# A change to a kernel

A Trainium2 kernel in Tile for eight cores. Each change is traced through the code before it is run; then its result is given, and at the end why.

## The inputs

From the reference program:

~~~python
D_MODEL = 1024
BATCH = 1
SEQ = 128
DEPTH = 2
DEC_BATCH = 1
DEC_SEQ = 1024
PAST_LEN = 256
GRID_W = 64
N_MIXERS = 2
N_HYENA = (DEPTH + 1) // 2
N_MLA = DEPTH // 2
EPS = 1e-6
HY_WIDTH = D_MODEL
SHORT_CONV = 3
FILTER_BANDS = 16
FILTER_EMB = 1 + 2 * FILTER_BANDS
FILTER_HIDDEN = 64
FAST_DECAY_PCT = 0.3
SLOW_DECAY_PCT = 1.5
DECAY_TARGET = 1e-2
N_HEADS = 16
Q_LORA = 384
KV_LORA = 256
QK_NOPE = 64
QK_ROPE = 32
V_HEAD = 64
ROPE_THETA = 10000.0
Q_BLOCK = 128
MLA_IN = Q_LORA + KV_LORA + QK_ROPE + N_HEADS * V_HEAD
kernel_name = 'hybrid_hyena_mla_diffusion_step'
_drawn_inputs = setup_float32
def setup_float32(seed: int = 0) -> dict:
    key = jax.random.key(0)
    ks = iter(jax.random.split(key, 40))
    f32 = jnp.float32
    def nrm(shape, s=1.0):
        return jax.random.normal(next(ks), shape, f32) * s
    D = D_MODEL
    return {
        'x_prompt': nrm((BATCH, SEQ, D)),
        'x_sample': nrm((DEC_BATCH, DEC_SEQ, D)),
        'cache_ckv': nrm((DEC_BATCH, N_MLA, PAST_LEN, KV_LORA)),
        'cache_kpe': nrm((DEC_BATCH, N_MLA, PAST_LEN, QK_ROPE)),
        'c': nrm((DEC_BATCH, D)),
        'c_ctx': nrm((D,)),
        'norm_w': 1.0 + nrm((DEPTH, D), 0.02),
        'ada_w': nrm((DEPTH, D, 3 * D), 0.5 * D ** -0.5),
        'ada_b': nrm((DEPTH, 3 * D), 0.02),
        'hy_w_in': nrm((N_HYENA, D, 4 * HY_WIDTH), D ** -0.5),
        'hy_conv_w': nrm((N_HYENA, SHORT_CONV, 3 * HY_WIDTH), 0.5),
        'hy_conv_b': nrm((N_HYENA, 3 * HY_WIDTH), 0.02),
        'hy_f_w1': nrm((N_HYENA, FILTER_EMB, FILTER_HIDDEN), FILTER_EMB ** -0.5),
        'hy_f_b1': nrm((N_HYENA, FILTER_HIDDEN), 0.02),
        'hy_f_freq': 1.0 + nrm((N_HYENA, FILTER_HIDDEN), 0.1),
        'hy_f_w2': nrm((N_HYENA, FILTER_HIDDEN, FILTER_HIDDEN), FILTER_HIDDEN ** -0.5),
        'hy_f_b2': nrm((N_HYENA, FILTER_HIDDEN), 0.02),
        'hy_f_w3': nrm((N_HYENA, FILTER_HIDDEN, 2 * HY_WIDTH), FILTER_HIDDEN ** -0.5),
        'hy_f_bias': nrm((N_HYENA, HY_WIDTH), 0.1),
        'hy_w_out': nrm((N_HYENA, HY_WIDTH, D), HY_WIDTH ** -0.5),
        'mla_w_in': nrm((N_MLA, D, MLA_IN), D ** -0.5),
        'mla_q_norm': 1.0 + nrm((N_MLA, Q_LORA), 0.02),
        'mla_w_qb': nrm((N_MLA, Q_LORA, N_HEADS * (QK_NOPE + QK_ROPE)), Q_LORA ** -0.5),
        'mla_kv_norm': 1.0 + nrm((N_MLA, KV_LORA), 0.02),
        'mla_w_kvb': nrm((N_MLA, KV_LORA, N_HEADS * (QK_NOPE + V_HEAD)), KV_LORA ** -0.5),
        'mla_w_o': nrm((N_MLA, N_HEADS * V_HEAD, D), (N_HEADS * V_HEAD) ** -0.5),
        'final_norm': 1.0 + nrm((D,), 0.02),
    }
def setup_float32(seed=0):
    import zlib
    import numpy as np
    out = dict(_drawn_inputs(seed))
    spreads = {}
    factors = {'cache_ckv': 8.0,
     'cache_kpe': 8.0,
     'norm_w': 2.977,
     'hy_conv_b': 8.0,
     'hy_f_b1': 8.0,
     'hy_f_freq': 8.0,
     'hy_f_b2': 8.0,
     'hy_f_bias': 3.347,
     'mla_q_norm': 8.0,
     'mla_kv_norm': 7.321,
     'final_norm': 7.588}
    for name, (base, spread) in spreads.items():
        noise = np.random.default_rng([zlib.crc32(name.encode()), seed]).standard_normal(out[name].shape)
        drawn = base * np.exp(spread * noise) if base else spread * noise
        out[name] = __import__('jax').numpy.asarray(drawn.astype(out[name].dtype))
    for name, factor in factors.items():
        out[name] = (out[name] * factor).astype(out[name].dtype)
    return out
def setup_inputs():
    return {k: jnp.asarray(v).astype(jnp.bfloat16) for k, v in setup_float32(0).items()}
~~~

## The kernel

This version passes the check below. Parts that the changes do not touch are left out, as marked.

~~~python
import math
import ml_dtypes
import numpy as np
import concourse.bass as bass
from concourse import mybir
from concourse.kernels.custom_comms.operand import get_peer_info
from concourse.libnrt import PhysicalAddress, logical_to_physical_core_id
from concourse.kernels.custom_comms.mesh import tile_mesh_allgather_device, tile_mesh_alltoall_device
AF = mybir.ActivationFunctionType
ALU = mybir.AluOpType
AX = mybir.AxisListType
BF = mybir.dt.bfloat16
H = mybir.dt.float16
F32 = mybir.dt.float32
G8 = [list(range(8))]
EPS = 1e-6
bf16 = ml_dtypes.bfloat16
def input_shard_spec():
    m = ("core_a", "core_b", "hbm")
    return {
        "ada_w": (None, None, m),
        "ada_b": (None, m),
        "hy_f_bias": (None, m),
        "mla_w_qb": (None, None, m),
        "mla_w_kvb": (None, None, m),
    }
def _consts():
# ... lines 28 to 33 left out
    TF = np.stack([np.cos(ang(t, ke)), np.sin(ang(t, kse)), np.cos(ang(t, ko)), np.sin(ang(t, ko))])
    wce = np.where(m == 0, 1.0, 2.0) / 2048.0
    wo = np.full(512, 2.0 / 2048.0)
    TI = np.stack([(TF[0] * wce).T, (TF[1] * wce).T, (TF[2] * wo).T, (TF[3] * wo).T])
    an2 = lambda k: np.pi * np.outer(t, k) / 1024.0
    TH = np.stack([np.cos(an2(ke)), np.sin(an2(ke)), np.cos(an2(ko)), np.sin(an2(ko))])
# ... lines 40 to 46 left out
    P = np.stack(
# ... lines 48 to 62 left out
    P = np.concatenate([P, ex[None]])
# ... lines 64 to 66 left out
    def feats(L):
        f32 = np.float32
        tt = np.linspace(0.0, 1.0, L, dtype=f32)[:, None]
        w = (f32(2.0 * math.pi / L) * np.arange(L, dtype=f32))[:, None]
        bands = np.linspace(1e-4, 15, 16, dtype=f32)[None, :]
        z = np.concatenate([tt, np.cos(bands * w), -np.sin(bands * w)], axis=-1).astype(np.float32)
        return z.T
# ... lines 74 to 99 left out
def kernel(tc, ins, outs):
    nc = tc.nc
    V, S, T, P = nc.vector, nc.scalar, nc.tensor, nc.gpsimd
    C = {k: nc.inline_tensor(v, name="cst" + k) for k, v in _consts().items()}
    pid = nc.partition_id()
    c128 = bass.ds(pid * 128, 128)
    c16 = bass.ds(pid * 16, 16)
    c64a = bass.ds(pid * 64, 64)
    c64b = bass.ds(pid * 64 + 512, 64)
    with tc.sbuf_pool(name="main", bufs=1) as sb:
        def tl(shape, dt, name):
            return sb.tile(shape, dt, name=name)
        s1cm = tc.sbuf_pool(name="ph1", bufs=1)
        s1 = s1cm.__enter__()
        adaw = [s1.tile([128, 8, 384], BF, name="adaw%d" % l) for l in range(2)]
        small = tl([38, 128], BF, "small")
        small2 = tl([17, 128], BF, "small2")
        IB = tl([128, 2, 128], BF, "IB")
        PT = tl([128, 9, 128], H, "PT")
        IH = tl([128, 128], H, "IH")
        win = s1.tile([128, 8, 4, 128], BF, name="win")
        zf = s1.tile([99, 1152], BF, name="zf")
        fw1 = s1.tile([99, 64], BF, name="fw1")
        fw2 = s1.tile([64, 64], BF, name="fw2")
        fw3 = s1.tile([64, 2, 128], BF, name="fw3")
        fv3 = s1.tile([3, 64], BF, name="fv3")
        fb = s1.tile([1, 128], BF, name="fb")
        dec = s1.tile([128, 1152], H, name="dec")
        xoA = s1.tile([80, 1024], BF, name="xoA", tag="xoA")
        xoB = s1.tile([64, 1024], BF, name="xoB", tag="xoB")
# ... lines 130 to 135 left out
        wmi = sb.tile([128, 8, 672], BF, name="wmi", tag="wmi")
        def late_loads():
            for t_ in range(2):
                nc.sync.dma_start(
                    out=coT[64 + 32 * t_ : 96 + 32 * t_], in_=C["CO"][bass.ds(pid, 1), :, t_, :].rearrange("a p t -> (a p) t")
                )
            nc.sync.dma_start(out=wqb[:], in_=ins["mla_w_qb"][0].rearrange("(k p) n -> p k n", p=128))
            nc.sync.dma_start(out=wkv[:], in_=ins["mla_w_kvb"][0].rearrange("(k p) n -> p k n", p=128))
            nc.sync.dma_start(out=cck[:], in_=ins["cache_ckv"][0, 0].rearrange("(a p) d -> p a d", p=128))
            nc.sync.dma_start(out=ckp[:], in_=ins["cache_kpe"][0, 0].rearrange("(a p) d -> p a d", p=128))
        def tab(nm):
            t_ = s1.tile([128, 4, 4, 512], H, name=nm, tag="tab", bufs=2)
            nc.sync.dma_start(out=t_[:], in_=C[nm][:])
            return t_
        E = mybir.EngineType
        man = tc.manual_schedule(engines={E.PE, E.Activation, E.DVE, E.Pool, E.SP})
        man.__enter__()
        nc.sync.dma_start(out=small[0:8, :], in_=ins["c"][0].rearrange("(k p) -> k p", p=128))
        nc.scalar.dma_start(out=IB[:], in_=C["IB"][:])
        nc.sync.dma_start(out=small[8:16, :], in_=ins["c_ctx"][:].rearrange("(k p) -> k p", p=128))
        nc.scalar.dma_start(out=xoA[0:16, :], in_=ins["x_prompt"][0][c16, :])
        nc.sync.dma_start(out=xoA[16:80, :], in_=ins["x_sample"][0][c64a, :])
        nc.scalar.dma_start(out=small[16:22, :], in_=ins["ada_b"][:, :].rearrange("l (k p) -> (l k) p", p=128))
        nc.sync.dma_start(out=adaw[0][:], in_=ins["ada_w"][0].rearrange("(k p) n -> p k n", p=128))
        nc.scalar.dma_start(out=small[22:38, :], in_=ins["norm_w"][:, :].rearrange("l (k p) -> (l k) p", p=128))
        nc.scalar.dma_start(out=IH[:], in_=C["IH"][:])
        nc.sync.dma_start(out=zf[:], in_=C["ZF"][:])
        for j in range(3):
            nc.sync.dma_start(out=fw1[33 * j : 33 * j + 33, :], in_=ins["hy_f_w1"][0])
        nc.scalar.dma_start(out=fv3[0:1, :], in_=ins["hy_f_b1"][:, :])
        nc.scalar.dma_start(out=fv3[1:2, :], in_=ins["hy_f_freq"][:, :])
        nc.scalar.dma_start(out=fv3[2:3, :], in_=ins["hy_f_b2"][:, :])
        nc.scalar.dma_start(out=fw2[:], in_=ins["hy_f_w2"][0])
        nc.sync.dma_start(out=xoB[:], in_=ins["x_sample"][0][c64b, :])
        wsrc = ins["hy_w_in"][0].rearrange("(k p) (b c) -> p k b c", p=128, b=4)
        nc.sync.dma_start(out=win[:, :, 2, :], in_=wsrc[:, :, 2, c128])
        nc.sync.dma_start(out=dec[:], in_=C["DC"][bass.ds(pid, 1)].rearrange("a p t -> (a p) t"))
        identb, ones = IB[:, 0, :], IB[:, 1, :]
        ident = IH[:]
        altc, sgn = PT[:, 8, 0:1], PT[0:1, 8, :]
        rows = {"c": 0, "ab": 16, "nw": 22, "qn": 38, "kn": 41, "cw0": 43, "cw1": 46, "cw2": 49, "cb": 52}
        vecs = tl([128, 55], F32, "vecs")
        vec = lambda key, j=0: vecs[:, rows[key] + j : rows[key] + j + 1]
        epsc = tl([128, 1], F32, "epsc")
        V.memset(epsc[:], EPS)
# ... lines 181 to 187 left out
        A = tl([128, 2, 2, 8], F32, "A")
        rcv = tl([128, 8, 144], H, "rcv")
        snd = tl([128, 8, 144], H, "snd")
        xoT = tl([128, 8, 144], BF, "xoT")
        big = sb.tile([128, 4, 8, 144], H, name="big", tag="big")
        with tc.psum_pool(name="ps1", bufs=8) as ps:
            def pb(shape, dt, name):
                return ps.tile(shape, dt, name=name, tag="b")
            pv = pb([128, 38], BF, "pv")
            T.transpose(pv[:], small[:], identb[0:38, 0:38])
            V.tensor_copy(out=vecs[:, 0:38], in_=pv[:])
            sc = tl([128, 8, 2], H, "sc")
            S.activation(
                sc[:].rearrange("p k c -> p c k"), vecs[:, 0:16].rearrange("p (c k) -> p c k", c=2), AF.Silu
            )
            def ada_mine(l):
                pa = pb([128, 3, 2], F32, "pa")
                for b in range(3):
                    for k in range(8):
                        T.matmul(
                            pa[:, b, :], lhsT=adaw[l][:, k, b * 128 : (b + 1) * 128], rhs=sc[:, k, :],
                            start=(k == 0), stop=(k == 7),
                        )
                am = tl([128, 3, 2], F32, "am%d" % l)
                ab = vecs[:, rows["ab"] + 3 * l : rows["ab"] + 3 * l + 3]
                V.tensor_tensor(out=am[:], in0=pa[:], in1=ab.unsqueeze(2).to_broadcast([128, 3, 2]), op=ALU.add)
                return am
            ag = [tl([128, 8, 6], F32, "ag%d" % l) for l in range(2)]
            def ada_gather(l, am):
                tile_mesh_allgather_device(
                    tc, ag[l][:], am[:].rearrange("p b c -> p (b c)"), "R p f -> S p R f", replica_groups=G8
                )
            def ada_mods(l):
                agv = ag[l][:].rearrange("p r (b c) -> p r b c", b=3)
                for cnd in range(2):
                    V.tensor_copy(
                        out=mods[:, l, cnd, :].rearrange("p (r b) -> p r b", b=3), in_=agv[:, :, :, cnd]
                    )
                    V.scalar_tensor_tensor(
                        out=A[:, l, cnd, :], in0=mods[:, l, cnd, 8:16], scalar=1.0,
                        in1=vecs[:, rows["nw"] + 8 * l : rows["nw"] + 8 * l + 8], op0=ALU.add, op1=ALU.mult,
                    )
            zc = [(0, 512), (512, 512), (1024, 128)]
            ss = tl([128, 4], F32, "ss")
            rr = tl([128, 2], F32, "rr")
            hm = [s1.tile([128, 8, w], H, name="hm%d" % w) for w in (80, 64)]
            hg = [s1.tile([128, 8, 8, w], H, name="hg%d" % w, tag="hg%d" % w) for w in (80, 64)]
            fv = tl([64, 8], F32, "fv")
            M = 12582912.0
            hd = s1.tile([64, 1152], F32, name="hd", tag="fA")
            nn = s1.tile([64, 1152], F32, name="nn", tag="fB")
            hq = s1.tile([64, 2, 1152], H, name="hq", tag="fC")
            h2 = s1.tile([64, 1152], H, name="h2")
            hh = s1.tile([128, 2, 1156], H, name="hh")
            hp = s1.tile([128, 2, 2, 512], H, name="hp")
            nrm = tl([128, 6], F32, "nrm")
            own = ((xoA, 80), (xoB, 64))
            def sq(i):
                src, n_ = own[i]
                jk = s1.tile([128, 1024], BF, name="jk", bufs=1)
                S.activation(
                    jk[0:n_, 0:512], src[:, 0:512], AF.Square, scale=1.0 / 32, accum_out=ss[0:n_, 2 * i : 2 * i + 1]
                )
                jv = s1.tile([80, 512], BF, name="jv", tag="jv")
                V.scalar_tensor_tensor(
                    out=jv[0:n_], in0=src[:, 512:1024], scalar=1.0 / 1024, in1=src[:, 512:1024], op0=ALU.mult,
                    op1=ALU.mult, accum_out=ss[0:n_, 2 * i + 1 : 2 * i + 2],
                )
                P.tensor_scalar(
                    rr[0:n_, i : i + 1], ss[0:n_, 2 * i : 2 * i + 1], ss[0:n_, 2 * i + 1 : 2 * i + 2], EPS,
                    op0=ALU.add, op1=ALU.add,
                )
                P.tensor_tensor(out=rr[0:n_, i : i + 1], in0=rr[0:n_, i : i + 1], in1=mhalf[0:n_], op=ALU.pow)
            def nt(i):
                src, n_ = own[i]
                xh = s1.tile([80, 1024], H, name="xh", tag="xh", bufs=2)
                V.tensor_scalar(xh[0:n_], src[:], rr[0:n_, i : i + 1], None, op0=ALU.mult)
                px = pb([128, 8, 80], H, "px")
                for k in range(8):
                    T.transpose(px[:, k, 0:n_], xh[0:n_, k * 128 : (k + 1) * 128], ident[0:n_, 0:n_])
                V.tensor_copy(out=hm[i][:], in_=px[:, :, 0:n_])
            def xo(i):
                src, n_ = own[i]
                px = pb([128, 8, 80], BF, "px")
                for k in range(8):
                    T.transpose(px[:, k, 0:n_], src[:, k * 128 : (k + 1) * 128], identb[0:n_, 0:n_])
                S.copy(out=xoT[:, :, 80 * i : 80 * i + n_], in_=px[:, :, 0:n_])
            pf = {}
            def L1mm(i):
                o, w = zc[i]
                pf[i] = pb([64, 512], F32, "pf")
                T.matmul(pf[i][:, 0:w], lhsT=fw1[:], rhs=zf[:, o : o + w], start=True, stop=True)
            def L2mm(i):
                o, w = zc[i]
                pf[i] = pb([64, 512], F32, "pf")
                T.matmul(pf[i][:, 0:w], lhsT=fw2[:], rhs=hq[:, 0, o : o + w], start=True, stop=False)
                T.matmul(pf[i][:, 0:w], lhsT=fw2[:], rhs=hq[:, 1, o : o + w], start=False, stop=True)
            def La(i, b):
                o, w = zc[i]
                S.activation(hd[:, o : o + w], pf[i][:, 0:w], AF.Identity, scale=fv[:, 3:4], bias=fv[:, b : b + 1])
            def Lv(i):
                o, w = zc[i]
                V.tensor_scalar(nn[:, o : o + w], hd[:, o : o + w], M, -M, op0=ALU.add, op1=ALU.add)
                V.tensor_tensor(out=hd[:, o : o + w], in0=hd[:, o : o + w], in1=nn[:, o : o + w], op=ALU.subtract)
            def L1s(i):
                o, w = zc[i]
                S.activation(nn[:, o : o + w], hd[:, o : o + w], AF.Sin, scale=6.283185)
                S.activation(hq[:, 0, o : o + w], hd[:, o : o + w], AF.Sin, scale=6.283185)
                V.tensor_tensor(
                    out=hq[:, 1, o : o + w], in0=nn[:, o : o + w], in1=hq[:, 0, o : o + w], op=ALU.subtract
                )
            def L2s(i):
                o, w = zc[i]
                S.activation(h2[:, o : o + w], hd[:, o : o + w], AF.Sin, scale=6.283185)
            def hhmm(h, i):
                o, w = zc[i]
                pf["h", h, i] = pb([128, 512], F32, "pf")
                T.matmul(pf["h", h, i][:, 0:w], lhsT=fw3[:, h, :], rhs=h2[:, o : o + w], start=True, stop=True)
            def hhv(h, i):
                o, w = zc[i]
                oo = o if o < 1024 else 1028
                V.tensor_tensor(out=hh[:, h, oo : oo + w], in0=pf["h", h, i][:, 0:w], in1=dec[:, o : o + w], op=ALU.mult)
            def habs(h):
                jk = s1.tile([128, 1024], BF, name="jk", bufs=1)
                S.activation(jk[:], hh[:, h, 0:1024], AF.Abs, accum_out=nrm[:, h : h + 1])
                jk = s1.tile([128, 1024], BF, name="jk", bufs=1)
                S.activation(jk[:, 0:128], hh[:, h, 1028:1156], AF.Abs, accum_out=nrm[:, 2 + h : 3 + h])
            def hfold(h):
                for j, op in enumerate((ALU.add, ALU.subtract)):
                    V.tensor_tensor(out=hp[:, j, h, :], in0=hh[:, h, 0:512], in1=hh[:, h, 1024:512:-1], op=op)
            f3 = lambda t_: t_[:].rearrange("p r k t -> p r (k t)")
            f2 = lambda t_: t_[:].rearrange("p k t -> p (k t)")
            cccm = tc.collective(replica_groups=G8, shared_outs=[ag[0][:], f3(hg[0]), f3(hg[1])], sems=3)
            cc = cccm.__enter__()
            sq(0), sq(1)
            nt(0)
            am0 = ada_mine(0)
            nt(1)
            pat = "R p f -> S p R f"
            na = cc.remote_dma_broadcast_einops(
                ag[0][:], am0[:].rearrange("p b c -> p (b c)"), remote_sem=cc.sems[0], repeat=pat
            )
            n0 = cc.remote_dma_broadcast_einops(f3(hg[0]), f2(hm[0]), remote_sem=cc.sems[1], repeat=pat)
            n1 = cc.remote_dma_broadcast_einops(f3(hg[1]), f2(hm[1]), remote_sem=cc.sems[2], repeat=pat)
            V.tensor_copy(out=win[0:1, 0, 1, 0:1], in_=hm[1][0:1, 0, 0:1])
            nc.sync.dma_start(out=win[:, :, 1, :], in_=wsrc[:, :, 1, c128])
            nc.sync.dma_start(out=fw3[:], in_=ins["hy_f_w3"][0].rearrange("j (h c) -> j h c", h=2)[:, :, c128])
            nc.sync.dma_start(out=fb[:], in_=ins["hy_f_bias"][:, :])
# ... lines 336 to 343 left out
            for b in (3, 0):
                nc.sync.dma_start(out=win[:, :, b, :], in_=wsrc[:, :, b, c128])
            TH = tab("TH")
            nc.sync.dma_start(out=PT[:], in_=C["PT"][:])
            nc.sync.dma_start(out=adaw[1][:], in_=ins["ada_w"][1].rearrange("(k p) n -> p k n", p=128))
            TF = tab("TF")
# ... lines 350 to 352 left out
            wins = s1.tile([128, 8, 4, 128], H, name="wins")
            def mkwins(sl):
                for k in range(8):
                    V.tensor_scalar(wins[:, k, sl, :], win[:, k, sl, :], A[:, 0, 0, k : k + 1], None, op0=ALU.mult)
            bias = tl([128, 4], F32, "bias")
            def mkbias(bs):
                pbi = pb([128, 2], F32, "pbi")
                for i, b in enumerate(bs):
                    for k in range(8):
                        T.matmul(
                            pbi[:, i : i + 1], lhsT=win[:, k, b, :], rhs=shb[:, k : k + 1], start=(k == 0), stop=(k == 7)
                        )
                for i, b in enumerate(bs):
                    V.tensor_copy(out=bias[:, b : b + 1], in_=pbi[:, i : i + 1])
            u = s1.tile([128, 3, 1156], H, name="u")
            for c0, c1 in ((0, 1), (1025, 1027), (1155, 1156)):
                P.memset(u[:, :, c0:c1], 0.0)
            def pmm(b, i):
                o, w = zc[i]
                pf[b, i] = pb([128, 512], F32, "pf")
                for k in range(8):
                    r_ = hP[:, k, :] if i == 2 else hg[0][:, :, k, 16:80] if i == 0 else hg[1][:, :, k, :]
                    T.matmul(
                        pf[b, i][:, 0:w], lhsT=(wins if o < 1024 else win)[:, k, b, :], rhs=r_,
                        start=(k == 0), stop=(k == 7),
                    )
            def pev(b, i):
                o, w = zc[i]
                kw = dict(bias=bias[:, b : b + 1]) if o < 1024 else {}
                if b == 3:
                    oo = o if o < 1024 else 1026
                    S.activation(sgt[:, oo : oo + w], pf[b, i][:, 0:w], AF.Silu, **kw)
                else:
                    d = u[:, b, (1 + o if o < 1024 else 1027) :][:, 0:w]
                    S.activation(d, pf[b, i][:, 0:w], AF.Identity, **kw)
            def conv(b, out, m):
                S.activation(out, u[:, b, 1:1155], AF.Identity, scale=vec("cw1", b), bias=vec("cb", b))
                for j in (0, 2):
                    V.scalar_tensor_tensor(
                        out=out, in0=u[:, b, j : j + 1154], scalar=vec("cw%d" % j, b), in1=out, op0=ALU.mult, op1=ALU.add
                    )
                if m is not None:
                    V.tensor_tensor(out=m, in0=m, in1=out, op=ALU.mult)
            pfv = pb([64, 4], BF, "pfv")
            T.transpose(pfv[:, 0:3], fv3[:], identb[0:3, 0:3])
            V.tensor_copy(out=fv[:, 0:3], in_=pfv[:, 0:3])
            V.tensor_scalar(fv[:, 3:4], fv[:, 1:2], 1.0 / (2 * math.pi), None, op0=ALU.mult)
            V.tensor_tensor(out=fv[:, 4:5], in0=fv[:, 0:1], in1=fv[:, 3:4], op=ALU.mult)
            V.tensor_tensor(out=fv[:, 5:6], in0=fv[:, 2:3], in1=fv[:, 3:4], op=ALU.mult)
            L1mm(0), L1mm(1), L1mm(2)
            La(0, 4), La(1, 4), La(2, 4), Lv(0), L1s(0), Lv(1), L1s(1), Lv(2), L1s(2)
            xo(0), xo(1)
            cc.wait_inc(cc.sems[0], na, acquire=[ag[0][:]])
            cc.wait_inc(cc.sems[1], n0, acquire=[f3(hg[0])])
            cc.wait_inc(cc.sems[2], n1, acquire=[f3(hg[1])])
            cccm.__exit__(None, None, None)
            hP = s1.tile([128, 8, 128], H, name="hP", tag="xoA")
            L2mm(0), L2mm(1), L2mm(2)
            ada_mods(0)
            V.tensor_copy(out=shb[:], in_=mods[:, 0, 0, 0:8])
            mkwins(slice(2, 3)), mkbias((2,))
            La(0, 5), La(1, 5), La(2, 5), Lv(0), L2s(0), Lv(1), L2s(1), Lv(2), L2s(2)
            for k in range(8):
                P.tensor_scalar(
                    hP[:, k, :].rearrange("p (r t) -> p r t", r=8), hg[0][:, :, k, 0:16], A[:, 0, 1, k : k + 1],
                    mods[:, 0, 1, k : k + 1], op0=ALU.mult, op1=ALU.add,
                )
            for b in (3, 0):
                for k in range(8):
                    P.tensor_scalar(wins[:, k, b, :], win[:, k, b, :], A[:, 0, 0, k : k + 1], None, op0=ALU.mult)
            UC = s1.tile([128, 4496], H, name="UC")
            cvv = UC[:, 0:1154]
            z = UC[:, 1156:2310]
            sgt = UC[:, 2312:3466]
            uv = UC[:, 3468:4492].rearrange("p (a t) -> p a t", a=2)
            P.memset(sgt[:, 1024:1026], 0.0)
            pmm(2, 0), pev(2, 0), pmm(2, 1), pev(2, 1)
            hhmm(0, 0), hhmm(0, 1), hhmm(0, 2), mkwins(slice(1, 2)), mkbias((1,))
            hhv(0, 0), hhv(0, 1), hhv(0, 2), habs(0), hfold(0)
            pmm(1, 0), pev(1, 0)
            pv2 = pb([128, 17], BF, "pv")
            T.transpose(pv2[:], small2[:], identb[0:17, 0:17])
            V.tensor_copy(out=vecs[:, 38:55], in_=pv2[:])
            hhmm(1, 0), hhmm(1, 1), hhmm(1, 2)
            pmm(1, 1), hhv(1, 0), hhv(1, 1), hhv(1, 2), pev(1, 1), habs(1), hfold(1)
            V.reciprocal(nrm[:, 0:4], nrm[:, 0:4])
            V.tensor_scalar(nrm[:, 0:4], nrm[:, 0:4], 16.0, None, op0=ALU.mult)
            V.tensor_scalar(nrm[:, 4:6], nrm[:, 1:4:2], -1.0, None, op0=ALU.mult)
            dg = s1.tile([128, 6, 128], H, name="dg")
            for i in range(6):
                V.tensor_scalar(dg[:, i, :], ident, nrm[:, i : i + 1], None, op0=ALU.mult)
            pmm(2, 2), pev(2, 2), pmm(1, 2), pev(1, 2), mkbias((3, 0))
            conv(2, z, None)
            pmm(3, 0), pev(3, 0), pmm(3, 1), pev(3, 1), pmm(3, 2), pev(3, 2)
            conv(1, cvv, z)
            for a in range(2):
                V.tensor_tensor(
                    out=uv[:, a, :], in0=z[:, 0:512], in1=z[:, 1023:511:-1], op=(ALU.add, ALU.subtract)[a]
                )
            pmm(0, 0), pev(0, 0), pmm(0, 1), pev(0, 1), pmm(0, 2), pev(0, 2)
            am1 = ada_mine(1)
            TI = [s1.tile([128, 2, 4, 512], H, name="TI%d" % i, tag="hg%d" % w) for i, w in enumerate((80, 64))]
# ... lines 455 to 458 left out
            ffT = s1.tile([128, 4, 4, 128], H, name="ffT")
            for i in range(4):
                p = pb([128, 4, 128], F32, "pf")
                for j in range(4):
                    cs_ = slice(j * 128, (j + 1) * 128)
                    T.matmul(p[:, j, :], lhsT=hp[:, i % 2, 0, cs_], rhs=dg[:, 0, :], start=True, stop=False)
                    if i < 2 and j == 0:
                        T.matmul(p[:, j, :], lhsT=e0[:], rhs=fb[:], start=False, stop=False)
                    T.matmul(
                        p[:, j, :], lhsT=hp[:, i % 2, 1, cs_], rhs=dg[:, 1 if i < 2 else 4, :], start=False, stop=True
                    )
                S.copy(out=ffT[:, i], in_=p[:])
            fpT = s1.tile([128, 2, 128], H, name="fpT")
            p = pb([128, 2, 128], F32, "pf")
            e512 = s1.tile([1, 2, 128], H, name="e512")
            pe = pb([1, 2, 128], F32, "pf")
            for i in range(2):
                T.matmul(p[:, i, :], lhsT=hh[:, 0, 1028:1156], rhs=dg[:, 2, :], start=True, stop=False)
                if i == 0:
                    T.matmul(p[:, i, :], lhsT=e0[:], rhs=fb[:], start=False, stop=False)
                T.matmul(p[:, i, :], lhsT=hh[:, 1, 1028:1156], rhs=dg[:, 3 + 2 * i, :], start=False, stop=True)
                T.matmul(pe[:, i, :], lhsT=hh[:, 0, 512:513], rhs=dg[:, 0, :], start=True, stop=False)
                T.matmul(pe[:, i, :], lhsT=hh[:, 1, 512:513], rhs=dg[:, 1 + 3 * i, :], start=False, stop=True)
            V.tensor_copy(out=fpT[:], in_=p[:])
            S.copy(out=e512[:], in_=pe[:])
            conv(0, cvv, sgt)
            HH = s1.tile([128, 2, 2, 4, 128], H, name="HH")
            HB = s1.tile([128, 2, 4, 128], H, name="HB")
            def spectrum(gs):
                for g, src, par, ri, edge in gs:
                    p = pb([128, 4, 128], F32, "pf")
                    for i in range(4):
                        for kt in range(4):
                            T.matmul(
                                p[:, i, :], lhsT=TH[:, g, kt, i * 128 : (i + 1) * 128], rhs=ffT[:, src, kt, :],
                                start=(kt == 0), stop=(kt == 3 and edge is None),
                            )
                        if edge is not None:
                            T.matmul(p[:, i, :], lhsT=sgn, rhs=e512[:, edge, :], start=False, stop=True)
                    S.copy(out=HH[:, par, ri], in_=p[:])
# ... lines 499 to 506 left out
            uvT = s1.tile([128, 2, 4, 128], H, name="uvT", tag="uvT")
# ... lines 508 to 512 left out
            zpT = s1.tile([128, 128], H, name="zpT")
# ... lines 514 to 516 left out
            Hp = s1.tile([128, 3, 128], H, name="Hp")
# ... lines 518 to 528 left out
            Zp = s1.tile([128, 2, 128], H, name="Zp")
            S.copy(out=Zp[:], in_=pz[:])
            Yp = s1.tile([128, 4, 128], H, name="Yp")
# ... lines 532 to 538 left out
            ZZ = s1.tile([128, 2, 2, 512], H, name="ZZ", tag="fA")
            YY = s1.tile([128, 2, 2, 4, 128], H, name="YY", tag="fB")
            m1 = s1.tile([128, 2, 512], H, name="m1", tag="xh", bufs=2)
            m2 = s1.tile([128, 2, 512], H, name="m2", tag="xh", bufs=2)
            def forward(g, src, par, ri):
                p = pb([128, 4, 128], F32, "pf")
                for i in range(4):
                    for kt in range(4):
                        T.matmul(
                            p[:, i, :], lhsT=TF[:, g, kt, i * 128 : (i + 1) * 128], rhs=uvT[:, src, kt, :],
                            start=(kt == 0), stop=(kt == 3),
                        )
                S.copy(out=ZZ[:, par, ri, :], in_=p[:].rearrange("p i c -> p (i c)"))
            def product(par):
                for ci, m_ in ((0, m1), (1, m2)):
                    h_ = HH[:, par] if (ci == 0 or par == 1) else HB[:]
                    V.tensor_tensor(
                        out=m_[:], in0=h_.rearrange("p r i c -> p r (i c)"),
                        in1=ZZ[:, par, ci, :].unsqueeze(1).to_broadcast([128, 2, 512]), op=ALU.mult,
                    )
                yv = YY[:, par].rearrange("p r i c -> p r (i c)")
                V.tensor_tensor(out=yv[:, 0, :], in0=m1[:, 0, :], in1=m2[:, 1, :], op=ALU.subtract)
                V.tensor_tensor(out=yv[:, 1, :], in0=m1[:, 1, :], in1=m2[:, 0, :], op=ALU.add)
# ... lines 562 to 579 left out
            Qs = s1.tile([128, 512], F32, name="Qs", tag="fC")
            last_act = S.copy(out=Qs[:], in_=pQ[:])
            yy = s1.tile([128, 2, 512], H, name="yy", tag="uvT")
# ... lines 583 to 600 left out
        def tl2(shape, dt, name):
            return late.tile(shape, dt, name=name)
        wmg = late.tile([128, 8, 1024], BF, name="wmg", tag="wmg")
        csT = late.tile([96, 2, 1024], F32, name="csT", tag="csT")
# ... lines 605 to 617 left out
        K = tl2([128, 2, 1408], H, "K")
        Q = tl2([128, 2, 1152], H, "Q")
        VV = tl2([128, 11, 4, 64], H, "VV")
# ... lines 621 to 661 left out
        BUFS = {"s": 5, "v": 2, "g": 1}
        side_tag = ["s"]
        def pb(shape, dt, name, tag="s"):
            tag = "v" if tag == "v" else side_tag[-1]
            return ps.tile(shape, dt, name=name, tag=tag, bufs=BUFS[tag])
# ... lines 667 to 670 left out
        V.tensor_copy(out=cT[:], in_=p[:])
# ... lines 672 to 674 left out
        V.tensor_copy(out=K[64:96, 0, 1024:1280], in_=p[64:96, :])
        V.tensor_copy(out=K[0:32, 1, 1024:1280], in_=p[64:96, :])
        xa = s2.tile([128, 8, 144], H, name="xa")
        sq = s2.tile([128, 8, 144], BF, name="sq")
        pss = pb([128, 144], F32, "pss", "v")
        def ssum(mp):
            for k in (2 * mp, 2 * mp + 1):
                T.matmul(pss[:], lhsT=ones, rhs=sq[:, k, :], start=(k == 0), stop=(k == 7))
        for mp in range(4):
# ... lines 684 to 693 left out
            xg = s2.tile([128, 2, 144], H, name="xg", bufs=2)
# ... lines 695 to 699 left out
        def grow(dst, o, w, h):
            p = pb([128, 4, 128], F32, "po", "s")
            for j in range(4):
                T.matmul(p[0:w, j, :], lhsT=big[:, 3, 4 * h + j, o : o + w], rhs=ident, start=True, stop=True)
            return lambda: S.copy(out=dst[:, h * 512 : (h + 1) * 512], in_=p[0:w].rearrange("p j c -> p (j c)"))
        def xrow():
            p = pb([128, 8, 128], H, "po", "s")
            for k in range(8):
                T.transpose(p[0:80, k, :], x1T[:, k, 0:80], ident)
            return lambda: S.copy(out=x1t[:], in_=p[0:80].rearrange("p k c -> p (k c)"))
        def rstd(out, p, n):
            S.activation(out, p, AF.Ln, scale=1.0 / n, bias=epsc[:])
            S.activation(out, out, AF.Exp, scale=-0.5)
        r1 = s2.tile([128, 144], F32, name="r1")
        r1b = s2.tile([128, 144], H, name="r1b")
# ... lines 715 to 718 left out
        h2h = [s2.tile([128, 4, 144], H, name="h2%d" % hf) for hf in range(2)]
# ... lines 720 to 725 left out
        gg = s2.tile([128, 8, 144], F32, name="gg")
        tg = s2.tile([128, 8, 144], F32, name="tg")
        def gate(mp):
            p = pb([128, 2, 144], F32, "po", "x")
            for i in range(2):
                m = 2 * mp + i
                mm(p[:, i, :], lambda k: wmg[:, k, m * 128 : (m + 1) * 128])
            S.copy(out=gg[:, 2 * mp : 2 * mp + 2, :], in_=p[:])
        def gate_max():
            P.tensor_scalar(tg[:], gg[:], -80.0, None, op0=ALU.max)
        def gate_fin(i):
            hv = slice(4 * (i % 2), 4 * (i % 2) + 4)
            if i < 6:
                kw = dict(bias=1.0) if i // 2 == 1 else dict(scale=-1.0)
                S.activation(tg[:, hv], tg[:, hv], AF.Ln if i // 2 == 1 else AF.Exp, **kw)
            else:
                P.tensor_tensor(out=sg2[:], in0=tg[:], in1=gg[:], op=ALU.mult)
        minek = s2.tile([128, 3, 144], H, name="minek")
        P.memset(minek[:, 2, :], 0.0)
        mineq = s2.tile([128, 3, 144], H, name="mineq")
        def mm(p, w):
            for k in range(8):
                T.matmul(p, lhsT=w(k), rhs=h2h[k // 4][:, k % 4, :], start=(k == 0), stop=(k == 7))
        if True:
            lat, rl = {}, {}
            def lat_mm(key, c0, nt, tag):
                lat[key] = pb([128, nt, 144], F32, "po", tag)
                for i in range(nt):
                    mm(lat[key][:, i, :], lambda k: wmi[:, k, c0 + i * 128 : c0 + (i + 1) * 128])
                sq_ = s2.tile([128, nt, 144], BF, name="sq" + key)
                S.activation(sq_[:], lat[key][:], AF.Square)
                return sq_
            def lat_norm(key, sq_, nt, out):
                pr = pb([128, 144], F32, "po", "v")
                for i in range(nt):
                    T.matmul(pr[:], lhsT=ones, rhs=sq_[:, i, :], start=(i == 0), stop=(i == nt - 1))
                r = s2.tile([128, 144], F32, name="r" + key)
                rstd(r[:], pr[:], 128 * nt)
                for i in range(nt):
                    V.scalar_tensor_tensor(
                        out=out[:, i, :], in0=lat[key][:, i, :], scalar=vec(key, i), in1=r[:], op0=ALU.mult, op1=ALU.mult
                    )
# ... lines 768 to 774 left out
            k1 = s2.tile([128, 144], F32, name="k1")
# ... lines 776 to 788 left out
        wog = late.tile([128, 8, 1024], H, name="wog", tag="wmg")
        def fold(*ks):
            for k in ks:
                P.tensor_tensor(out=wog[:, k, :], in0=wo[:, k, :], in1=gall[:], op=ALU.mult)
        o2 = [tl2([128, 8, w], H, "o2%d" % i) for i, (o, w) in enumerate(groups)]
        s3 = late
        stg = s3.tile([128, 3, 128], H, name="stg")
        def ksl(slot, o, w):
            if o < 1024:
                return kvg[:, o // 128 : (o + w) // 128, slot, 16:144]
            if o < 1280:
                return cT[:, slot, o - 1024 : o - 1024 + w]
            return stg[:, slot, o - 1280 : o - 1280 + w]
        def kexp(parts, tag):
            p = pb([128, 512], F32, "pt", tag)
            o0 = parts[0][0]
            w0 = sum(w for _, w in parts)
            for o, w in parts:
                for k in range(2):
                    T.matmul(
                        p[:, o - o0 : o - o0 + w], lhsT=wkn[:, k, :], rhs=ksl(k, o, w), start=(k == 0), stop=(k == 1)
                    )
            return p, o0, w0
        def kput(pk, h, eng):
            p, o0, w0 = pk
            r = slice(64 * h, 64 * h + 64)
            if eng is S:
                S.copy(out=K[r, h, o0 : o0 + w0], in_=p[r, 0:w0])
            else:
                V.tensor_copy(out=K[r, h, o0 : o0 + w0], in_=p[r, 0:w0])
        def krope(h):
            p0 = 64 - 64 * h
            E_ = P if h else V
            E_.tensor_copy(
                out=K[p0 : p0 + 32, h, 0:1024].rearrange("p (r t) -> p r t", r=8), in_=kvg[64:96, :, 2, 16:144]
            )
            E_.tensor_copy(out=K[p0 : p0 + 32, h, 1280:1408], in_=stg[64:96, 2, :])
        scale = 1.0 / math.sqrt(96.0)
        qt1 = s2.tile([96, 2, 512], H, name="qt1")
        qsl = {0: (16, 64), 512: (80, 64), 1024: (0, 16)}
        def qexp(o, w):
            c0, cw = qsl[o]
            p = pb([128, 512], F32, "pt", "x")
            for k in range(3):
                T.matmul(p[:, 0:w], lhsT=wqn[:, k, :], rhs=qg[:, :, k, c0 : c0 + cw], start=(k == 0), stop=(k == 2))
            S.activation(Q[0:64, 0, o : o + w], p[0:64, 0:w], AF.Copy, scale=-scale)
            S.activation(Q[64:128, 1, o : o + w], p[64:128, 0:w], AF.Copy, scale=-scale)
# ... lines 836 to 864 left out
        def vexp(k0):
            kts = list(range(k0, min(k0 + 4, 11)))
            p = pb([128, 4, 2, 64], F32, "pt", "s")
            for i, kt in enumerate(kts):
                for k in range(2):
                    T.matmul(
                        p[:, i], lhsT=ksl(k, kt * 128, 128), rhs=wvv[:, k, :, 64:128], start=(k == 0), stop=(k == 1)
                    )
            S.copy(out=VV[:, k0 : k0 + len(kts), 0:4:3, :], in_=p[:, 0 : len(kts)])
        mx = s3.tile([128, 3, 18], F32, name="mx")
        nm = s3.tile([128, 18], F32, name="nm")
        KQ = [(0, 96), (0, 128)]
# ... lines 877 to 881 left out
        KEYS = ((0, 512), (512, 512), (1024, 256))
        def score(i, j):
            p = ps.tile([128, 512], F32, name="sc", tag="s", bufs=5)
# ... lines 885 to 918 left out
        def turn(i):
            for g in range(2):
                p = ps.tile([128, 5, 128], H, name="pt", tag="s", bufs=5)
                for k in range(5):
                    T.transpose(p[:, k, :], eS[:, i % 3, (5 * g + k) * 128 : (5 * g + k + 1) * 128], ident)
                (V.tensor_copy if g else S.copy)(out=eT[:, i % 4, 5 * g : 5 * g + 5, :], in_=p[:])
        def norm(po, c0, h, q0, qw):
            n0, d0 = (0, 64) if h == 0 else (64, 0)
            den = s3.tile([128, 512], F32, name="den", tag="den", bufs=2)
            S.activation(den[n0 : n0 + 64, 0:qw], po[d0 : d0 + 64, c0 : c0 + qw], AF.Ln)
            S.activation(den[n0 : n0 + 64, 0:qw], den[n0 : n0 + 64, 0:qw], AF.Exp, scale=-1.0)
            late_v.append(lambda: norm_v(po, den, c0, h, q0, qw))
# ... lines 931 to 975 left out
        eS = sb.tile([128, 3, 1280], H, name="eS", tag="big")
        eT = sb.tile([128, 4, 10, 128], H, name="eT", tag="wmi")
        LAG, BYDMA = 4, 15
# ... lines 979 to 990 left out
        }
        def step(i, norm_now=True):
            score(i, 0)
            if tiles[i]:
# ... lines 995 to 1011 left out
        def flush(keep=0):
            while len(late_v) > keep:
                late_v.pop(0)()
        def states(d):
# ... lines 1016 to 1019 left out
            def fin():
                sto = s3.tile([128, 128], BF, name="sto%d" % d)
                V.tensor_copy(out=sto[:, 0:cw], in_=p[:, 0:cw])
                if slot < 2:
                    nc.sync.dma_start(out=outs[2][0, 0][:, slot * 128 : (slot + 1) * 128], in_=sto[:])
                else:
                    nc.sync.dma_start(out=outs[3][0, 0], in_=sto[:, 0:32])
# ... lines 1027 to 1029 left out
        r2 = [s3.tile([128, 8, w], H, name="r2%d" % gi) for gi, (o, w) in enumerate(groups)]
        og = [s3.tile([128, 8, w], H, name="og%d" % gi) for gi, (o, w) in enumerate(groups)]
        ya = [wout[0:80], ya1[:]]
        yb = [s3.tile([w, 1024], BF, name="y%d" % gi) for gi, (o, w) in enumerate(groups)]
        jk = s3.tile([80, 1024], BF, name="jk")
        x2 = s3.tile([80, 1024], F32, name="x2")
        sts = [s3.tile([w, 3], F32, name="sts%d" % gi) for gi, (o, w) in enumerate(groups)]
# ... lines 1037 to 1039 left out
        ) as cc:
            def send(gi):
                n = cc.remote_dma_broadcast_einops(r2[gi][:], o2[gi][:], remote_sem=cc.sems[gi], rearrange=a2a)
                cc.wait_inc(cc.sems[gi], n, acquire=[r2[gi][:]])
# ... lines 1044 to 1061 left out
            def store(*pieces):
                for arm in tc.SwitchCoreId([E.SP], n=256):
                    if arm.logical % 8 == 0:
                        for dst, own, got in pieces:
                            dv = dst.rearrange("(r p) d -> p r d", r=8)
                            nc.sync.dma_start(out=dv[:, 0], in_=own)
                        for dst, own, got in pieces:
                            dv = dst.rearrange("(r p) d -> p r d", r=8)
                            nc.sync.dma_start(out=dv[:, 1:8], in_=got[:, 1:8])
            def ogate(gi):
                o, w = groups[gi]
                V.tensor_tensor(out=og[gi][:], in0=r2[gi][:], in1=sg2[:, :, o : o + w], op=ALU.mult)
            def rms(gi, parts):
                w = groups[gi][1]
                t_ = sts[gi]
                for src, c_, a_ in parts:
                    S.activation(jk[0:w, c_], src, AF.Square, scale=1.0 / 32, accum_out=t_[:, a_ : a_ + 1])
                V.scalar_tensor_tensor(
                    out=t_[:, 0:1], in0=t_[:, 0:1], scalar=t_[:, 1:2], in1=t_[:, 2:3], op0=ALU.add, op1=ALU.add
                )
                S.activation(t_[:, 0:1], t_[:, 0:1], AF.Ln, bias=epsc[0:w])
                S.activation(t_[:, 0:1], t_[:, 0:1], AF.Exp, scale=-0.5)
            w0 = groups[0][1]
            pf0 = s3.tile([80, 1024], H, name="pf0", tag="pf")
            pw = {}
            CH = (slice(0, 512), slice(512, 768), slice(768, 1024))
            def warm(n_):
                p = pb([128, 512], F32, "pt")
                for _ in range(n_):
                    T.matmul(p[:], lhsT=ident, rhs=K[:, 1, 0:512], start=True, stop=True)
            def t0_mm(c_):
                p = pb([w0, 512], F32, "pw", "v") if c_.start < 768 else pb([w0, 512], F32, "pw")
                pw[c_.start] = p[:, 0 : c_.stop - c_.start]
                for k in range(8):
                    T.matmul(pw[c_.start], lhsT=og[0][:, k, :], rhs=wo[:, k, c_], start=(k == 0), stop=(k == 7))
            def t0_res(c_):
                V.tensor_tensor(out=x2[:, c_], in0=pw[c_.start], in1=gb[:, c_], op=ALU.mult)
                V.tensor_tensor(out=x2[:, c_], in0=x2[:, c_], in1=x1t[:, c_], op=ALU.add)
                P.tensor_tensor(out=pf0[:, c_], in0=x2[:, c_], in1=fnb[0:w0, c_], op=ALU.mult)
            def t0_norm():
                rms(0, [(x2[:, c_], c_, n_) for n_, c_ in enumerate(CH)])
                V.tensor_scalar(yb[0][:], pf0[:], sts[0][:, 0:1], None, op0=ALU.mult)
# ... lines 1104 to 1118 left out
            p1t = [ps.tile([64, 512], F32, name="p1", tag="s", bufs=5) for n_ in range(3)]
# ... lines 1120 to 1138 left out
            pf1 = s3.tile([64, 1024], H, name="pf1", tag="pf")
# ... lines 1140 to 1150 left out
~~~

## The check

Each version is built for the chip and then run in the instruction-level simulator with its race detector on. The run must end, and the outputs must be finite and agree with the reference within bounds. A version can fail by a data race, a semaphore race, a deadlock, NaN or inf, wrong values, a read of memory that it has not written, or a refusal by the build. The simulator fills memory that was never written with NaN and refuses most reads of bytes that still belong to an earlier tile. Tile gives a tile its slot at its first write; tiles of one tag take their slots in the order in which the code first writes them, while other ready work may be reordered; a deadlock over slots is found when the kernel is built.

## Change 1, to the kernel above

~~~diff
--- before.py
+++ after.py
@@ -152,23 +152,22 @@
         man.__enter__()
         nc.sync.dma_start(out=small[0:8, :], in_=ins["c"][0].rearrange("(k p) -> k p", p=128))
         nc.scalar.dma_start(out=IB[:], in_=C["IB"][:])
+        nc.gpsimd.dma_start(out=xoA[0:16, :], in_=ins["x_prompt"][0][c16, :])
         nc.sync.dma_start(out=small[8:16, :], in_=ins["c_ctx"][:].rearrange("(k p) -> k p", p=128))
-        nc.scalar.dma_start(out=xoA[0:16, :], in_=ins["x_prompt"][0][c16, :])
+        nc.scalar.dma_start(out=small[16:22, :], in_=ins["ada_b"][:, :].rearrange("l (k p) -> (l k) p", p=128))
         nc.sync.dma_start(out=xoA[16:80, :], in_=ins["x_sample"][0][c64a, :])
-        nc.scalar.dma_start(out=small[16:22, :], in_=ins["ada_b"][:, :].rearrange("l (k p) -> (l k) p", p=128))
+        nc.scalar.dma_start(out=small[22:38, :], in_=ins["norm_w"][:, :].rearrange("l (k p) -> (l k) p", p=128))
         nc.sync.dma_start(out=adaw[0][:], in_=ins["ada_w"][0].rearrange("(k p) n -> p k n", p=128))
-        nc.scalar.dma_start(out=small[22:38, :], in_=ins["norm_w"][:, :].rearrange("l (k p) -> (l k) p", p=128))
-        nc.scalar.dma_start(out=IH[:], in_=C["IH"][:])
-        nc.sync.dma_start(out=zf[:], in_=C["ZF"][:])
+        nc.sync.dma_start(out=xoB[:], in_=ins["x_sample"][0][c64b, :])
         for j in range(3):
-            nc.sync.dma_start(out=fw1[33 * j : 33 * j + 33, :], in_=ins["hy_f_w1"][0])
+            nc.gpsimd.dma_start(out=fw1[33 * j : 33 * j + 33, :], in_=ins["hy_f_w1"][0])
         nc.scalar.dma_start(out=fv3[0:1, :], in_=ins["hy_f_b1"][:, :])
         nc.scalar.dma_start(out=fv3[1:2, :], in_=ins["hy_f_freq"][:, :])
         nc.scalar.dma_start(out=fv3[2:3, :], in_=ins["hy_f_b2"][:, :])
-        nc.scalar.dma_start(out=fw2[:], in_=ins["hy_f_w2"][0])
-        nc.sync.dma_start(out=xoB[:], in_=ins["x_sample"][0][c64b, :])
+        nc.sync.dma_start(out=zf[:], in_=C["ZF"][:])
         wsrc = ins["hy_w_in"][0].rearrange("(k p) (b c) -> p k b c", p=128, b=4)
         nc.sync.dma_start(out=win[:, :, 2, :], in_=wsrc[:, :, 2, c128])
+        nc.sync.dma_start(out=fw2[:], in_=ins["hy_f_w2"][0])
         nc.sync.dma_start(out=dec[:], in_=C["DC"][bass.ds(pid, 1)].rearrange("a p t -> (a p) t"))
         identb, ones = IB[:, 0, :], IB[:, 1, :]
         ident = IH[:]
@@ -195,6 +194,7 @@
                 return ps.tile(shape, dt, name=name, tag="b")
             pv = pb([128, 38], BF, "pv")
             T.transpose(pv[:], small[:], identb[0:38, 0:38])
+            V.tensor_copy(out=IH[:], in_=identb)
             V.tensor_copy(out=vecs[:, 0:38], in_=pv[:])
             sc = tl([128, 8, 2], H, "sc")
             S.activation(
@@ -271,7 +271,11 @@
                 px = pb([128, 8, 80], BF, "px")
                 for k in range(8):
                     T.transpose(px[:, k, 0:n_], src[:, k * 128 : (k + 1) * 128], identb[0:n_, 0:n_])
-                S.copy(out=xoT[:, :, 80 * i : 80 * i + n_], in_=px[:, :, 0:n_])
+                return lambda: V.tensor_copy(out=xoT[:, :, 80 * i : 80 * i + n_], in_=px[:, :, 0:n_])
+            def warm(n_):
+                p = pb([128, 512], F32, "pf")
+                for _ in range(n_):
+                    T.matmul(p[:], lhsT=win[:, 0, 2, :], rhs=win[:, 0:4, 2, :], start=True, stop=True)
             pf = {}
             def L1mm(i):
                 o, w = zc[i]
@@ -293,6 +297,8 @@
                 o, w = zc[i]
                 S.activation(nn[:, o : o + w], hd[:, o : o + w], AF.Sin, scale=6.283185)
                 S.activation(hq[:, 0, o : o + w], hd[:, o : o + w], AF.Sin, scale=6.283185)
+            def L1d(i):
+                o, w = zc[i]
                 V.tensor_tensor(
                     out=hq[:, 1, o : o + w], in0=nn[:, o : o + w], in1=hq[:, 0, o : o + w], op=ALU.subtract
                 )
@@ -319,10 +325,9 @@
             f2 = lambda t_: t_[:].rearrange("p k t -> p (k t)")
             cccm = tc.collective(replica_groups=G8, shared_outs=[ag[0][:], f3(hg[0]), f3(hg[1])], sems=3)
             cc = cccm.__enter__()
-            sq(0), sq(1)
-            nt(0)
+            sq(0), nt(0)
             am0 = ada_mine(0)
-            nt(1)
+            sq(1), nt(1)
             pat = "R p f -> S p R f"
             na = cc.remote_dma_broadcast_einops(
                 ag[0][:], am0[:].rearrange("p b c -> p (b c)"), remote_sem=cc.sems[0], repeat=pat
@@ -400,18 +405,17 @@
             V.tensor_tensor(out=fv[:, 4:5], in0=fv[:, 0:1], in1=fv[:, 3:4], op=ALU.mult)
             V.tensor_tensor(out=fv[:, 5:6], in0=fv[:, 2:3], in1=fv[:, 3:4], op=ALU.mult)
             L1mm(0), L1mm(1), L1mm(2)
-            La(0, 4), La(1, 4), La(2, 4), Lv(0), L1s(0), Lv(1), L1s(1), Lv(2), L1s(2)
-            xo(0), xo(1)
+            x0, x1 = xo(0), xo(1)
+            La(0, 4), La(1, 4), La(2, 4), Lv(0), Lv(1), L1s(0), Lv(2), x0(), L1s(1), L1d(0), L1s(2), L1d(1), x1(), L1d(2)
+            warm(5)
             cc.wait_inc(cc.sems[0], na, acquire=[ag[0][:]])
             cc.wait_inc(cc.sems[1], n0, acquire=[f3(hg[0])])
             cc.wait_inc(cc.sems[2], n1, acquire=[f3(hg[1])])
             cccm.__exit__(None, None, None)
             hP = s1.tile([128, 8, 128], H, name="hP", tag="xoA")
-            L2mm(0), L2mm(1), L2mm(2)
             ada_mods(0)
             V.tensor_copy(out=shb[:], in_=mods[:, 0, 0, 0:8])
-            mkwins(slice(2, 3)), mkbias((2,))
-            La(0, 5), La(1, 5), La(2, 5), Lv(0), L2s(0), Lv(1), L2s(1), Lv(2), L2s(2)
+            mkwins(slice(2, 3)), mkbias((2,)), warm(3)
             for k in range(8):
                 P.tensor_scalar(
                     hP[:, k, :].rearrange("p (r t) -> p r t", r=8), hg[0][:, :, k, 0:16], A[:, 0, 1, k : k + 1],
@@ -426,15 +430,17 @@
             sgt = UC[:, 2312:3466]
             uv = UC[:, 3468:4492].rearrange("p (a t) -> p a t", a=2)
             P.memset(sgt[:, 1024:1026], 0.0)
-            pmm(2, 0), pev(2, 0), pmm(2, 1), pev(2, 1)
-            hhmm(0, 0), hhmm(0, 1), hhmm(0, 2), mkwins(slice(1, 2)), mkbias((1,))
-            hhv(0, 0), hhv(0, 1), hhv(0, 2), habs(0), hfold(0)
+            pmm(2, 0)
+            L2mm(0), L2mm(1), L2mm(2)
+            La(0, 5), La(1, 5), La(2, 5), Lv(0), Lv(1), Lv(2), pev(2, 0), L2s(0), L2s(1), L2s(2)
+            pmm(2, 1), pev(2, 1), mkwins(slice(1, 2)), mkbias((1,))
             pmm(1, 0), pev(1, 0)
+            hhmm(0, 0), hhmm(0, 1), hhmm(0, 2), hhv(0, 0), hhv(0, 1), hhv(0, 2), habs(0), hfold(0)
+            hhmm(1, 0), hhmm(1, 1), hhmm(1, 2), hhv(1, 0), hhv(1, 1), hhv(1, 2)
+            pmm(1, 1), pev(1, 1), habs(1), hfold(1)
             pv2 = pb([128, 17], BF, "pv")
             T.transpose(pv2[:], small2[:], identb[0:17, 0:17])
             V.tensor_copy(out=vecs[:, 38:55], in_=pv2[:])
-            hhmm(1, 0), hhmm(1, 1), hhmm(1, 2)
-            pmm(1, 1), hhv(1, 0), hhv(1, 1), hhv(1, 2), pev(1, 1), habs(1), hfold(1)
             V.reciprocal(nrm[:, 0:4], nrm[:, 0:4])
             V.tensor_scalar(nrm[:, 0:4], nrm[:, 0:4], 16.0, None, op0=ALU.mult)
             V.tensor_scalar(nrm[:, 4:6], nrm[:, 1:4:2], -1.0, None, op0=ALU.mult)
~~~

### Trace

1. The diff, hunk by hunk.
 - Load hunk: `xoA[0:16]` and the three `fw1` pieces move to the gpsimd queue, `small[16:22]`, `small[22:38]`, `xoB`, `zf` and `fw2` are reordered or move queue, and the load of `IH` is gone.
 - `V.tensor_copy(out=IH[:], in_=identb)` is added after the `pv` transpose.
 - `xo` returns a closure copying on V instead of S. `warm` is new, with a `[128, 512]` F32 tile of tag "b".
 - `L1s` loses its subtract, which becomes `L1d`.
 - `sq(1)` moves behind `ada_mine(0)`.
 - The `La/Lv/L1s` chain is interleaved, and `warm(5)` and `warm(3)` are added.
 - `L2mm` and the second sine layer move behind `pmm(2, 0)`; the `hhmm/hhv` groups and `pv2` are reordered.

2. Loads. `xoA` is [80, 1024]: gpsimd writes partitions 0 to 15, sync writes 16 to 79. The ranges are disjoint and together cover what `sq(0)` reads, `src[:, 0:512]` and `src[:, 512:1024]` on 80 partitions. `fw1` gets 0-32, 33-65 and 66-98, all 99 rows. `small` gets 0-7, 8-15, 16-21 and 22-37, all 38. Is any of these a cast or a transpose? The inputs are bfloat16 and the tiles are BF, so each is a plain copy, and the Trainium skill (DMA: Bandwidth & Descriptors) lets GpSimd issue plain DMAs. Different queues give no order, but Tile waits on each writer through the tile, so the reader waits for all pieces. `c16` is an expression over `pid`, already used from two queues; how the builder materialises it on Pool is not printed. That point rests on the builder.

3. Who writes `IH` now? `identb` is `IB[:, 0, :]`, [128, 128] BF, filled by `nc.scalar.dma_start(out=IB[:], ...)`. The copy converts to H, and zeros and ones are exact in both types. Is `C["IH"]` really the identity? Its body is in `_consts`, left out; but `ident` is used only as a transpose operand, as `rhs=ident` in `grow`, and as the diagonal in `dg`, and `identb` has the same role in the transposes. First reader of `IH` is `nt(0)`, after the copy in trace order, so a read-after-write wait is made between V and PE. On V the copy precedes `vecs` and waits only for the DMA of `IB`. Closed by `V.tensor_copy(out=IH[:], in_=identb)`.

4. `sq(0), nt(0)`, then `ada_mine(0)`, then `sq(1), nt(1)`. `jk` has one slot, written on S by both calls in order; `jv` has tag "jv", written on V by both; `xh` has two slots. `ss` columns 0, 1 belong to i=0 and 2, 3 to i=1; `rr` columns 0 and 1. V runs jv(0), xh(0), evacuation of `px`, the `am0` add, jv(1), xh(1), evacuation. PE runs eight transposes, 24 matmuls, eight transposes. Does PE wait on something V holds back? `ada_mine` needs `sc` from S, issued before `sq(0)`; V's add needs `pa`, written ahead of `nt(1)`. Every wait points backward in this order, so no cycle forms.

5. `warm`: `lhsT=win[:, 0, 2, :]` is [128, 128], `rhs=win[:, 0:4, 2, :]` is [128, 4, 128], 512 columns, out 2 KiB, one bank. Both operands are BF in SBUF. Slot 2 of `win` is filled whole by the load `wsrc[:, :, 2, c128]`, traced earlier, so no NaN source. Later loads to slots 1, 3 and 0 are other bytes. Nothing reads the tile, so the data is discarded. Does the later `def warm` in the same function disturb it? The rebinding comes after these calls run, and `pb` still names the first one then.

6. `xo` closures. `px`, `n_` and `i` are locals of each call, so `x0` copies to columns 0-79 and `x1` to 80-143, all 144 of `xoT`. VectorE may read BF from PSUM at element alignment per the PSUM page of the Trainium skill, and the destination is SBUF. `hP` takes the slot of `xoA`: the readers of `xoA` are `sq(0)`, `nt(0)` and the transposes of `xo(0)`, all traced before the first Pool write of `hP`. The delayed copy reads `px`, not `xoA`.

7. Sine layer one. For chunk 0: La writes hd, Lv writes nn and rewrites hd, L1s overwrites nn and writes `hq[:, 0]`, L1d reads both. Could L1s(0) overwrite nn before Lv(0) has read it? Lv(0) precedes L1s(0) in the list, so the V-to-S dependency is recorded. L1d(0) runs after L1s(1) in the list, but L1s(1) touches columns 512-1023 only. L1d(2), columns 1024-1151, follows L1s(2). Each chunk's subtract follows both its sines.

8. Layer two. `L2mm(i)` reads `hq` after all L1d. `La(i, 5)` writes hd after the S reads in L1s on the same tile; `Lv(i)` writes nn after L1d(i) on V. `L2s(0..2)` follow all Lv. Does `pf` get mixed up? Keys are 0..2 for L1/L2, `(2, 0)` and so on for pmm, `("h", h, i)` for hhmm. Layer one's La run before `L2mm` rebinds keys 0..2, and `pf[2, 0]` is untouched. `pev(2, 0)` needs `bias[:, 2:3]` from `mkbias((2,))`, earlier, and `pmm(2, 0)` needs `mkwins(slice(2, 3))`, earlier.

9. Slots of tag "b", eight. In trace order: pfv is evacuated; L1 takes 3, xo 2, so 5 live; three La release 3; x0 and x1 release 2; warm 1 without reader. Then pbi 1, freed, warm 1; pmm(2,0) 1 plus L2mm 3 makes 4 live, all evacuated before pmm(2,1). Then pmm(2,1), pbi, pmm(1,0), singly; hhmm(0) 3, freed by hhv; hhmm(1) 3, freed; pmm(1,1), pv2, each freed. The peak is 5 unless left-out tiles stay live; lines 336-343 and 350-352 are left out. The trace order is a sequential order that never needs a ninth slot, and each engine follows it, so a slot cycle is not formed by the printed lines.

10. The rest of the reorder. `hhmm` reads `h2` after L2s and `fw3`, loaded early; `hhv` reads `dec`. `habs(0)` and `hfold(0)` come after all three hhv(0), and `habs(1)`, `hfold(1)` after hhv(1). The reciprocal follows both habs, so `nrm[:, 0:4]` is full. `vecs[:, 38:55]` is written before the first `conv(2, z, None)`. The zero columns of `hh` are written in lines left out, which the diff does not touch. `fw2` on sync precedes `L2mm` in the trace.

11. The collective: the waits `cc.wait_inc(cc.sems[0..2], ...)` and their `acquire` lists keep their order, with `hg` and `ag` read only after `cccm.__exit__`. `warm(5)` touches neither.

12. Weighing: no fault follows from the printed lines. The riskiest new access is `ident`'s new source, closed by the V copy before `nt(0)`; next is the moved layer two, closed by the list order of `L1d` before `L2mm`. The remaining doubt is the gpsimd load with a `pid` offset and hidden PSUM tiles. The forecast is that the version passes.

Verdict before the run: it passes the check (chance of passing: 88 in 100).

### Result

The version passed the check.

## Why change 1 passed

A near version read memory that it had not written, or went out of bounds:

~~~text
concourse.bass_interp.WorkerFailure: Worker process crashed during simulation: 1 (exit code 1), 2 (exit code 1), 4 (exit code 1), 5 (exit code 1), 6 (exit code 1), 7 (exit code 1), 8 (exit code 1)
Worker 1 raised ValueError: fw1_116: access pattern [[2112, 3], [1, 2112]] at element offset 0, with 2-byte elements, spans bytes [0, 4224) of each partition, counted from the tensor's first byte there, but the tensor's bytes there are [0, 128). On trn2 a run past the end does not wrap into the next partition: it lands on whatever is allocated after the tensor in the same one. Keep the access inside the tensor, or allocate one tensor that covers the whole range
[cut]
~~~

From that version to this one:

~~~diff
--- before.py
+++ after.py
@@ -160,8 +160,6 @@
         nc.sync.dma_start(out=adaw[0][:], in_=ins["ada_w"][0].rearrange("(k p) n -> p k n", p=128))
         nc.sync.dma_start(out=xoB[:], in_=ins["x_sample"][0][c64b, :])
-        nc.sync.dma_start(
-            out=fw1[:].rearrange("(j p) n -> j p n", j=3),
-            in_=ins["hy_f_w1"][0].unsqueeze(0).to_broadcast([3, 33, 64]),
-        )
+        for j in range(3):
+            nc.gpsimd.dma_start(out=fw1[33 * j : 33 * j + 33, :], in_=ins["hy_f_w1"][0])
         nc.scalar.dma_start(out=fv3[0:1, :], in_=ins["hy_f_b1"][:, :])
         nc.scalar.dma_start(out=fv3[1:2, :], in_=ins["hy_f_freq"][:, :])
~~~

Among the moved loads the tightest is `fw1`, a [99, 64] BF tile filled with three copies of a 33-row weight. The version loads it as `for j in range(3)` with `nc.gpsimd.dma_start(out=fw1[33 * j : 33 * j + 33, :], ...)`: each destination takes its 33 partitions through dim 0 and stays inside a row of 64 elements, 128 bytes. Together the pieces write partitions 0-32, 33-65 and 66-98 before `L1mm` reads `fw1[:]`. The kernel before the change had the same three slices, on the sync queue.

The near version used one DMA with `out=fw1[:].rearrange("(j p) n -> j p n", j=3)`, which leaves only the block index `j` in dim 0 and puts the 33 partitions of each block in a later dimension. The message prints the pattern `[[2112, 3], [1, 2112]]`: 2112 is 33 * 64, so each of three leading steps carries a run of 2112 elements, bytes [0, 4224) where the tensor has [0, 128). The deciding rule is on the Trainium skill's DMA page: partitions come from dim 0 alone, and a run past the end of a row continues in the same partition; the message states the second half. The separate slices remove that pattern.

Elsewhere, `V.tensor_copy(out=IH[:], in_=identb)` comes before the first use of `ident`, and every `L1d` precedes `L2mm`.

On a chip. No chip run of this version is shown, and a pass in the simulator leaves that open.

The trace in hindsight. The forecast was right. Step 2 looked at the load that the near version breaks: it recounted `fw1` as 0-32, 33-65 and 66-98, all 99 rows. It did not state the dim-0 rule that the near version's pattern breaks.

Step 3 is false in "`ident` is used only as a transpose operand, as `rhs=ident` in `grow`, and as the diagonal in `dg`": the later `warm` also has `lhsT=ident`. Step 2 is false in "already used from two queues" as said of `c16`: in the printed lines before the change `c16` is in one load, on the scalar queue, and it is `pid` that reaches two queues, through `c16` there and `c64a`, `c64b` and `c128` on sync.

The open doubts in steps 2 and 9, the gpsimd load with a `pid` offset and PSUM tiles in left-out lines, are settled for the build and the simulator by the pass. Steps 3, 9 and 10 rested partly on left-out lines: the content of `C["IH"]`, tiles that might stay live, and the writers of the gap columns of `hh`.

To carry over. When a change rewrites loads that fill blocks of partitions of one SBUF tile, check that each DMA reaches its partitions through dim 0 and that every run stays within the tile's bytes in one partition.
